# A change to a kernel

A Trainium2 kernel in raw Bass. Each change is traced through the code before it is run; then its result is given, and at the end why.

## The inputs

From the reference program:

~~~python
D_MODEL = 1024
BATCH = 1
SEQ = 256
DEPTH = 2
D_MIX = D_MODEL
CONV_CH = D_MIX // 2
SGU_CH = D_MIX - CONV_CH
CONV_GROUPS = 8
SGU_HEADS = 4
SGU_HEAD_DIM = SGU_CH // SGU_HEADS
CONV_WIDTH = 31
CHUNK = 128
D_IN = 2 * CONV_CH + 2 * SGU_CH
D_FF = 2816
N_EXPERTS = 8
TOP_K = 2
N_DENSE = (DEPTH + 1) // 2
N_MOE = DEPTH // 2
EPS = 1e-6
DEPTH_2 = 1
N_META = 16
BLOCK = 128
PAD = BLOCK - N_META
HEAD_DIM = 64
SB_HEADS = 8
SB_WIDTH = SB_HEADS * HEAD_DIM
SWA_Q_HEADS = 16
SWA_KV_HEADS = 2
SWA_GROUP = SWA_Q_HEADS // SWA_KV_HEADS
SWA_WIDTH = SWA_Q_HEADS * HEAD_DIM
SWA_KV_WIDTH = SWA_KV_HEADS * HEAD_DIM
WINDOW = 128
ROPE_THETA = 10000.0
RMS_EPS = 1e-6
SPLITS = (SB_WIDTH, SB_WIDTH, SB_WIDTH, SWA_WIDTH, SWA_KV_WIDTH, SWA_KV_WIDTH, SB_WIDTH, SWA_WIDTH, D_MODEL, D_MODEL)
IN_COLS = sum(SPLITS)
_drawn_inputs = setup_inputs
def setup_inputs(seed=0):
    out = dict(first_inputs(seed))
    for name, value in second_inputs(seed + 1).items():
        if name != "x":
            out[name + "_2"] = value
    return out
def setup_inputs(seed=0):
    import zlib
    import numpy as np
    out = dict(_drawn_inputs(seed))
    spreads = {}
    factors = {'conv_nb': 3.478,
     'sgu_nb': 3.863,
     'norm_gain_2': 7.977,
     'attn_sinks_2': 8.0,
     'final_norm_gain_2': 2.707}
    for name, (base, spread) in spreads.items():
        noise = np.random.default_rng([zlib.crc32(name.encode()), seed]).standard_normal(out[name].shape)
        drawn = base * np.exp(spread * noise) if base else spread * noise
        out[name] = __import__('jax').numpy.asarray(drawn.astype(out[name].dtype))
    for name, factor in factors.items():
        out[name] = (out[name] * factor).astype(out[name].dtype)
    return out
~~~

## The kernel

This version passes the check below. Parts that the changes do not touch are left out, as marked.

~~~python
import numpy as np
import concourse.bass as bass
from concourse import mybir
F32 = mybir.dt.float32
F32R = mybir.dt.float32r
BF16 = mybir.dt.bfloat16
I32 = mybir.dt.int32
ALU = mybir.AluOpType
ACT = mybir.ActivationFunctionType
AX = mybir.AxisListType
P = 128
T = 256
NB = T // P
D = 1024
KT = D // P
# ... lines 16 to 20 left out
FF = 2816
FT = FF // P
NE = 8
EPS = 1e-6
ITEMS = NE + (2 * T) // (P + 1)
NEG = -1e30
RAWS, SPLITS = 4, 3
RAWSB = 3
# ... lines 29 to 36 stand in the diff
BCH_IN, BCH_SB, BCH_SW, BCH_OUT = 20, 2, 4, 4
Q2W = 320
META = 16
HD = 64
# ... lines 41 to 44 left out
O_SBQ, O_SBK, O_SBV, O_SWQ = 0, 512, 1024, 1536
# ... lines 46 to 49 left out
def constants():
    i = np.arange(P)
    ident = np.eye(P)
    iota = np.tile(i[None, :], (P, 1))
    small = np.concatenate([ident, iota], 1)
# ... lines 55 to 63 left out
    mix = np.concatenate([causal, centre, mean8.reshape(P, -1), spread8.reshape(P, -1)], 1)
    before = (i[:, None] < i[None, :]).astype(float)
    e = np.arange(NE)
    earlier = np.tile((e[None, :] < e[:, None]).astype(float).reshape(1, -1), (P, 1))
    route = np.concatenate([before, np.ones((P, P)), earlier, np.tile(e[None, :], (P, 1))], 1)
# ... lines 69 to 74 left out
    half = HD // 2
    inv = np.float32(10000.0) ** (-np.arange(half, dtype=np.float32) / half)
    def angles(pos):
        a = pos.astype(np.float32)[:, None] * inv.astype(np.float32)[None, :]
        c, s = np.cos(a), np.sin(a)
        return np.concatenate([c, c], 1), np.concatenate([-s, s], 1)
    parts = [upto, -np.ones((P, P)), sbmask, np.concatenate([meta, own], 1), np.concatenate([prev, own], 1)]
# ... lines 82 to 89 stand in the diff
    def nbytes(shape, dt):
        return (int(np.prod(shape[1:])) * size[dt] + 31) // 32 * 32
    def place(name, shape, dt, cursor=None):
        cur = at if cursor is None else cursor
        t = nc.alloc_sbuf_tensor_at(name, list(shape), dt, offset=cur[0])
        cur[0] += nbytes(shape, dt)
        return t
    ring_at = at[0]
    raw = place("raw", [P, RAWS, SLOT], F32)
    high = place("high", [P, SPLITS, SLOT], F32R)
    low = place("low", [P, SPLITS, SLOT], F32R)
# ... lines 101 to 107 left out
    xT_hi = place("xT_hi", [P, KT, T], F32R)
    xT_lo = place("xT_lo", [P, KT, T], F32R)
    gain = place("gain", [P, D], F32)
    small = place("small", [P, 2 * P], F32)
    ident, iota = small[:, 0:P], small[:, P:2 * P]
    eps = place("eps", [P, 1], F32)
# ... lines 114 to 122 stand in the diff
    assert R0 + 56320 <= nc.sbuf_usable_end, (R0, nc.sbuf_usable_end)
    xn = nc.alloc_sbuf_tensor_at("xn", [P, NB, D], F32, offset=R0)
    cur = [R0 + 8192]
# ... lines 126 to 151 left out
    cur = [R0]
# ... lines 153 to 156 left out
    cur = [R0]
    eT_hi = place("eT_hi", [P, FT, P], F32R, cur)
    eT_lo = place("eT_lo", [P, FT, P], F32R, cur)
    eh = place("eh", [P, FF], F32, cur)
# ... lines 161 to 170 stand in the diff
    earlier = croute[:, 2 * P:2 * P + NE * NE].rearrange("p (a b) -> p a b", a=NE)
    number = croute[:, 2 * P + NE * NE:]
    router = place("router", [P, KT, NE], F32, cur)
    router_hi = place("router_hi", [P, KT, NE], F32R, cur)
    router_lo = place("router_lo", [P, KT, NE], F32R, cur)
    assert cur[0] <= nc.sbuf_usable_end
    cur = [R0 + 22528]
# ... lines 178 to 181 left out
    chosen = place("chosen", [P, NB, NE], F32, cur)
    top = place("top", [P, NB], F32, cur)
    share = place("share", [P, NB, NE], F32, cur)
    total = place("total", [P, NB], F32, cur)
    place_in = place("place_in", [P, NB, NE], F32, cur)
    crowd = place("crowd", [P, NE], F32, cur)
    crowds = place("crowds", [P, NE, NE], F32, cur)
# ... lines 189 to 195 stand in the diff
    mT_lo = place("mT_lo", [P, KT, P], F32R, spare)
# ... lines 197 to 200 left out
    cur = [R0]
# ... lines 202 to 221 left out
    cur = [work]
# ... lines 223 to 237 left out
    cur = [gates_at]
# ... lines 239 to 243 left out
    ps = nc.alloc_psum_tensor("ps", [P, 8, 512], F32)
    TP = (4, 5)
    DOWN = (6, 7, 0, 1)
    def f(t):
        return t.bitcast(F32)
    def sem(name):
        return nc.alloc_semaphore(name)
    w_landed = [sem(f"w_landed{s}") for s in range(RAWS)]
    hi_made, lo_made, w_used = sem("hi_made"), sem("lo_made"), sem("w_used")
    wb_landed = [sem(f"wb_landed{s}") for s in range(RAWSB)]
    bhi_made, blo_made, bw_used = sem("bhi_made"), sem("blo_made"), sem("bw_used")
    x_landed = [sem(f"x_landed{b}") for b in range(NB)]
    gain_landed = [sem("gain0_landed"), sem("gain_landed")]
    region_free = sem("region_free")
    small_landed, gain_b_landed = sem("small_landed"), sem("gain_b_landed")
    mix_landed, route_landed, second_landed = sem("mix_landed"), sem("route_landed"), sem("second_landed")
    eps_made = sem("eps_made")
    sumsq_made = [sem(f"sumsq_made{b}") for b in range(NB)]
# ... lines 262 to 281 left out
    router_hi_made, router_lo_made = sem("router_hi_made"), sem("router_lo_made")
# ... lines 283 to 300 stand in the diff
    def mixer_source(l, j):
        if j < 8:
            q, kh = Z_ORDER[j // 2], j % 2
# ... lines 304 to 313 left out
    wg_v = a["moe_wg"].rearrange("l e (t p) n -> (l e) p t n", p=P)
    wu_v = a["moe_wu"].rearrange("l e (t p) n -> (l e) p t n", p=P)
# ... lines 316 to 325 stand in the diff
    def slot_view(ring, s, rows, width, kt=None):
        return ring[:, s, 0:rows * width].rearrange("p (t n) -> p t n", t=rows)
    def load(sp, c, src):
        if c >= RAWS:
            sp.wait_ge(lo_made, c - RAWS + 1)
        rows, width = src.shape[1], src.shape[2]
        sp.dma_start(slot_view(raw, c % RAWS, rows, width), src).then_inc(w_landed[c % RAWS], 16)
    def load_item(sp, i, j, src):
        sp.wait_ge(lo_made, chunk(i, j - RAWS + 1))
        rows, width = src.shape[1], src.shape[2]
# ... lines 336 to 360 left out
    def three(out, xh, xl, wh, wl, first, last):
        nc.tensor.matmul(out, xh, wh, start=first, stop=False)
        nc.tensor.matmul(out, xh, wl, start=False, stop=False)
        return nc.tensor.matmul(out, xl, wh, start=False, stop=last)
    def row_product(hT, lT, tiles, s, acc_of, blocks, first, last, rings=None, done=None):
        hr, lr = rings or (high, low)
        wh, wl = (slot_view(r, s, len(tiles), D) for r in (hr, lr))
# ... lines 368 to 380 left out
        for n, t in enumerate(tiles):
            for b in range(blocks):
# ... lines 383 to 393 stand in the diff
    xm_landed, meta_sum, meta_std, meta_made = sem("xm_landed"), sem("meta_sum"), sem("meta_std"), sem("meta_made")
# ... lines 395 to 414 left out
    META_TILES = {1: (192, 320, 0), 2: (0, 320, 128), 3: (0, 320, 448), 4: (0, 256, 768), 8: (0, 256, 1024)}
    META_ORDER = sorted(META_TILES)
    SBO, SWO = O_SBQ, O_SWQ
# ... lines 418 to 433 left out
    def second_loads(sp, n_items):
# ... lines 435 to 438 left out
        for c in range(BCH_IN + BCH_SB + BCH_SW + BCH_OUT):
# ... lines 440 to 448 left out
            sp.dma_start(slot_view(rawb, c % RAWSB, src.shape[1], src.shape[2]), src).then_inc(wb_landed[c % RAWSB], 16)
        for b in range(NB):
            sp.wait_ge(xn_made, 2 * NORMS - 1 + b)
# ... lines 452 to 460 stand in the diff
        pool.wait_ge(second_landed, 32)
        pool.tensor_copy(sbm[:, :], csec[:, 2 * P:3 * P]).then_inc(masks_made, 1)
        pool.tensor_copy(swm[:, :, :], csec[:, 3 * P:7 * P].rearrange("p (b n) -> p b n", b=NB)).then_inc(masks_made, 1)
        pool.tensor_copy(identb[:, :], ident).then_inc(masks_made, 1)
    def second_scalar(act, n_items, prepare, norm_std, xt_high):
        steps = [0]
        def step(ins):
            steps[0] += 1
            ins.then_inc(act_steps, 1)
            act.wait_ge(act_steps, steps[0])
        made = [0]
        def high_upto(c):
            while made[0] <= min(c, 29):
                c1 = made[0]
                act.wait_ge(wb_landed[c1 % RAWSB], 16 * (c1 // RAWSB + 1))
                if c1 >= SPLITS:
                    act.wait_ge(bw_used, c1 - SPLITS + 1)
                n = words_b(c1)
# ... lines 479 to 485 stand in the diff
        nc.scalar.activation(xm_junk[:, :], xm[:, :], ACT.Square, accum_out=meta_s[:, 0:1]).then_inc(meta_sum, 1)
        act.wait_ge(meta_sum, 1)
        nc.scalar.activation(meta_s[:, 1:2], meta_s[:, 0:1], ACT.Sqrt, bias=eps[0:META, 0:1], scale=1.0 / D).then_inc(meta_std, 1)
# ... lines 489 to 614 left out
    def second_vector(dve, n_items, step, norm_sum, norm_apply, xt_low):
        made = [0]
        def low_upto(c):
            while made[0] <= min(c, 29):
                c1 = made[0]
                dve.wait_ge(bhi_made, c1 + 1)
                n = words_b(c1)
# ... lines 622 to 628 stand in the diff
        dve.wait_ge(meta_std, 1)
        dve.wait_ge(gain_b_landed, 16)
        step(nc.vector.reciprocal(meta_s[:, 2:3], meta_s[:, 1:2]))
        nc.vector.scalar_tensor_tensor(xm[:, :], xm[:, :], meta_s[:, 2:3], gain_b[0:META, :], ALU.mult, ALU.mult).then_inc(meta_made, 1)
# ... lines 633 to 651 left out
        half = HD // 2
# ... lines 653 to 1021 left out
    with nc.Block() as block:
        @block.sync
        def _(sp):
            for b in range(NB):
                sp.dma_start(x[:, b, :], a["x"][0, b * P:b * P + P, :]).then_inc(x_landed[b], 16)
            sp.dma_start(gain[:, :], a["norm_mix"][0:1, :].to_broadcast([P, D])).then_inc(gain_landed[0], 16)
            sp.dma_start(small[:, :], a["c_small"]).then_inc(small_landed, 16)
            c = 0
            for l in range(2):
                for j in range(MIX_CHUNKS):
                    load(sp, c, mixer_source(l, j))
                    c += 1
                if l == 0:
# ... lines 1035 to 1045 stand in the diff
            with sp.Fori(NE, ITEMS) as i:
# ... lines 1047 to 1052 stand in the diff
        def _(pool):
            def load_gain(n, src):
                pool.wait_ge(xn_made, 2 * n)
                pool.dma_start(gain[:, :], src.to_broadcast([P, D])).then_inc(gain_landed[1], 16)
            def load_mix(l):
                rows = rows16[:, :]
                pool.dma_start(cmix[:, :], a["c_mix"]).then_inc(mix_landed, 16)
                pool.dma_start(rows[0:4, :], a["sgu_b"][l]).then_inc(mix_landed, 16)
                for n, name in enumerate(("conv_b", "conv_ng", "conv_nb")):
                    pool.dma_start(rows[4 + 4 * n:8 + 4 * n, :], a[name][l].rearrange("(t p) -> t p", p=P)).then_inc(mix_landed, 16)
# ... lines 1063 to 1091 left out
            pool.wait_ge(mix_landed, 16 * 18)
            diagonals(1)
# ... lines 1094 to 1099 stand in the diff
        def _(act):
            made = [0]
# ... lines 1102 to 1217 left out
            for b in range(NB):
                nc.scalar.activation(xn_hi[:, b, :], xn[:, b, :], ACT.Copy).then_inc(xs_hi, 1)
# ... lines 1220 to 1276 stand in the diff
            made = [0]
# ... lines 1278 to 1282 left out
            def step(ins):
                steps[0] += 1
                ins.then_inc(dve_steps, 1)
                dve.wait_ge(dve_steps, steps[0])
# ... lines 1287 to 1323 left out
            def mixer(l):
# ... lines 1325 to 1341 left out
                def conv(first_tap, last_tap):
                    for k in range(first_tap, last_tap):
                        for n, t in enumerate(DVE_TILES, base + len(DVE_TILES) * k):
# ... lines 1345 to 1349 left out
                            else:
                                dve.wait_ge(conv_step, n - len(DVE_TILES) + 1)
                                ins = nc.vector.scalar_tensor_tensor(yT[:, t, :], src, w, yT[:, t, :], ALU.mult, ALU.add)
# ... lines 1353 to 1371 left out
                for b in range(NB):
                    dve.wait_ge(sp_filled, 2 * l + b + 1)
                    dve.wait_ge(u_made, 2 * l + b + 1)
                    for hh in range(SH):
                        part = u[:, b, hh * P:hh * P + P]
                        ins = nc.vector.scalar_tensor_tensor(part, ps[:, b, hh * P:hh * P + P], cols[:, hh:hh + 1], part,
# ... lines 1378 to 1393 left out
                for m in range(2):
                    dve.wait_ge(rb_filled, 2 * l + m + 1)
                    dve.wait_ge(yc_made, 2 * l + m + 1)
                    nc.vector.tensor_tensor(yT[:, 2 * m:2 * m + 2, :], yT[:, 2 * m:2 * m + 2, :],
                                            ps[:, 3 - m, :].rearrange("p (t n) -> p t n", t=2), ALU.mult).then_inc(yn_made, 1)
                for m in range(2):
                    dve.wait_ge(cat_hi, 4 * l + 3 + m)
                    nc.vector.tensor_tensor(xT_lo[:, 2 * m:2 * m + 2, :], sq[:, 2 * m:2 * m + 2, :],
# ... lines 1402 to 1407 stand in the diff
                dve.wait_ge(x_landed[b], 16)
                norm_apply(0, xn, b)
# ... lines 1410 to 1415 left out
            for j in range(FFN_CHUNKS):
                low_upto(c0 + min(j + 2, FFN_CHUNKS + 1))
                if j < 16 and j % 2 == 1:
                    q = j // 2
                    for b in range(NB):
                        dve.wait_ge(w_used, MIX_CHUNKS + 2 * q + 2)
                        dve.wait_ge(silu_made, 2 * q + b + 1)
                        part = h[:, b, (q % 4) * TW:(q % 4) * TW + TW]
# ... lines 1424 to 1456 left out
            step(nc.vector.tensor_tensor(share[:, :, :], share[:, :, :],
                                         total[:, :].rearrange("p (b o) -> p b o", o=1).to_broadcast([P, NB, NE]), ALU.mult))
            dve.wait_ge(places_ready, 1)
            step(nc.vector.scalar_tensor_tensor(place_in[:, :, :], ps[:, 1, 0:NB * NE].rearrange("p (b e) -> p b e", b=NB), 1.0,
# ... lines 1461 to 1554 stand in the diff
                item(i, low_item)
            dve.wait_ge(routed, 1)
            n_items = dve.value_load(plan[0:1, 3:4], min_val=NE - 1, max_val=ITEMS - 1) + 1
# ... lines 1558 to 1567 stand in the diff
            def norm_transposes(n, tn, b):
# ... lines 1569 to 1728 left out
            nc.tensor.matmul(ps[:, 1, NE:2 * NE], before, chosen[:, 1, :], start=True, stop=False)
            nc.tensor.matmul(ps[:, 1, NE:2 * NE], ones, chosen[:, 0, :], start=False, stop=True)
            nc.tensor.matmul(ps[:, 1, 2 * NE:3 * NE], ones, chosen[:, 0, :], start=True, stop=False)
# ... lines 1732 to 1804 stand in the diff
            pe.wait_ge(routed, 1)
            n_items = pe.value_load(plan[0:1, 3:4], min_val=NE - 1, max_val=ITEMS - 1) + 1
# ... lines 1807 to 1815 stand in the diff
        "meta_tokens_2", "norm_gain_2", "w_in_2", "w_branch_sb_2", "w_branch_swa_2", "w_out_2", "attn_sinks_2",
# ... lines 1817 to 1831 left out
~~~

## The check

Each version is built for the chip and then run in the instruction-level simulator with its race detector on. The run must end, and the outputs must be finite and agree with the reference within bounds. A version can fail by a data race, a semaphore race, a deadlock, NaN or inf, wrong values, a read of memory that it has not written, or a refusal by the build. The simulator fills memory that was never written with NaN and refuses most reads of bytes that still belong to an earlier tile.

## Change 1, to the kernel above

~~~diff
--- before.py
+++ after.py
@@ -29,8 +29,10 @@
 SLOT = 3072
 MIX_CHUNKS = 12
 FFN_CHUNKS = 24
-GW = 704
 TW = 352
+HALF = FF // 2
+HT = FT // 2
+PIECES = ((0, 512), (512, 1024), (1024, HALF))
 LAYER_CHUNKS = MIX_CHUNKS + FFN_CHUNKS
 MOE0 = LAYER_CHUNKS + MIX_CHUNKS
 SLOTB = 2560
@@ -82,8 +84,9 @@
     for pos in (META + i, META + P + i, i):
         parts += angles(pos)
     second = np.concatenate(parts, 1)
+    zero = np.zeros((1, D))
     return {k: np.ascontiguousarray(v, dtype=np.float32) for k, v in
-            dict(c_small=small, c_mix=mix, c_route=route, c_second=second).items()}
+            dict(c_small=small, c_mix=mix, c_route=route, c_second=second, c_zero=zero).items()}
 def model_program(nc, a, out):
     at = [((nc.sbuf_base + 63) // 64) * 64]
     size = {F32: 4, F32R: 4, I32: 4, BF16: 2}
@@ -114,9 +117,9 @@
     sumsq = place("sumsq", [P, NB], F32)
     std = place("std", [P, NB], F32)
     rstd = place("rstd", [P, NB], F32)
-    items = place("items", [P, ITEMS + 1, 4], F32)
-    now = place("now", [P, 2], F32)
-    gates_now = place("gates_now", [P, 2], F32)
+    row_of = place("row_of", [P, 2, NB], F32)
+    row_idx = place("row_idx", [P, 2, NB], I32)
+    row_gate = place("row_gate", [P, 2, NB], F32)
     unused = place("unused", [P, 24], F32)
     plan = place("plan", [P, 4], I32)
     R0 = at[0]
@@ -161,10 +164,19 @@
     xn_hi = place("xn_hi", [P, NB, D], F32R, cur)
     xn_lo = place("xn_lo", [P, NB, D], F32R, cur)
     pick = place("pick", [P, NB, P], F32R, cur)
-    drop = place("drop", [P, NB, P], F32R, cur)
     assert cur[0] <= nc.sbuf_usable_end, cur
-    xe_hi, eo_hi = (xT_hi[:, 4 * n:4 * n + 4, :].rearrange("p a b -> p (a b)") for n in range(2))
-    xe_lo, eo_lo = (xT_lo[:, 4 * n:4 * n + 4, :].rearrange("p a b -> p (a b)") for n in range(2))
+    xe_hi = xT_hi[:, 0:4, :].rearrange("p a b -> p (a b)")
+    xe_lo = xT_lo[:, 0:4, :].rearrange("p a b -> p (a b)")
+    cur = [R0 + 33792]
+    second_at = [cur[0]]
+    xg = place("xg", [P, D], F32, cur)
+    eo = place("eo", [P, D], F32, cur)
+    y_first = place("y_first", [P, NB, D], F32, cur)
+    y_second = place("y_second", [P, NB, D], F32, second_at)
+    assert cur[0] <= nc.sbuf_usable_end, cur
+    xs = nc.dram_tensor("xs", ((ITEMS + 1) * P, D), F32, kind="Internal").ap()
+    ys = nc.dram_tensor("ys", (ITEMS * P, D), F32, kind="Internal").ap()
+    xs_v, ys_v = (t.rearrange("(i p) n -> i p n", p=P) for t in (xs, ys))
     cur = [nc.sbuf_usable_end // 32 * 32 - 2112]
     croute = place("croute", [P, 2 * P + NE * NE + NE], F32, cur)
     before, ones = croute[:, 0:P], croute[:, P:2 * P]
@@ -189,7 +201,11 @@
     crowd_at = place("crowd_at", [P, NE], F32, cur)
     which = place("which", [P, 3, NE], F32, cur)
     planf = place("planf", [P, 4], F32, cur)
-    dots = place("dots", [P, 3, 5, NE], F32, cur)
+    dots = place("dots", [P, 3, NE], F32, cur)
+    over = place("over", [P, NB, NE], F32, cur)
+    shift = place("shift", [P, NE], F32, cur)
+    dest = place("dest", [P, NB, NE], F32, cur)
+    same = place("same", [P, NB, NE], F32, cur)
     assert cur[0] <= R0 + 22528 + 11264, cur
     meta_kv = place("meta_kv", [P, 1280], F32, spare)
     mT_hi = place("mT_hi", [P, KT, P], F32R, spare)
@@ -283,18 +299,26 @@
     logits_ready, logit_made, expo_made = sem("logits_ready"), sem("logit_made"), sem("expo_made")
     chosen_made, places_ready, routed = sem("chosen_made"), sem("places_ready"), sem("routed")
     xs_hi, xs_lo = sem("xs_hi"), sem("xs_lo")
-    now_made, pick_made = sem("now_made"), sem("pick_made")
+    pick_made, rows_made = sem("pick_made"), sem("rows_made")
+    g0_filled, g0_hi, g0_freed = sem("g0_filled"), sem("g0_hi"), sem("g0_freed")
+    xs_zero, xs_landed, xg_landed = sem("xs_zero"), sem("xs_landed"), sem("xg_landed")
+    eo_made, eo_landed, y_landed, moe_added = sem("eo_made"), sem("eo_landed"), sem("y_landed"), sem("moe_added")
     tp_filled, tp_hi, tp_freed = sem("tp_filled"), sem("tp_hi"), sem("tp_freed")
     esilu_made, emult_made = sem("esilu_made"), sem("emult_made")
-    eo_hi_made, eo_lo_made = sem("eo_hi_made"), sem("eo_lo_made")
     Z_ORDER = (1, 0, 3, 2)
     DVE_TILES = (0, 1, 3)
     PE_TILE = 2
     OUT_ROWS = (4, 6, 0, 2)
     def down_tiles(d):
         return range(3 * d, min(3 * d + 3, FT))
+    def half_tiles(d):
+        first = HT * (d // 4) + 3 * (d % 4)
+        return range(first, min(first + 3, HT * (d // 4 + 1)))
     def words(c):
-        j = (c - MOE0) % FFN_CHUNKS if c >= MOE0 else c % LAYER_CHUNKS - MIX_CHUNKS
+        if c >= MOE0:
+            j = (c - MOE0) % FFN_CHUNKS
+            return 2 * HALF if j < 16 else D * len(half_tiles(j - 16))
+        j = c % LAYER_CHUNKS - MIX_CHUNKS
         if j < 0:
             return 2048
         return 8 * TW if j < 16 else D * len(down_tiles(j - 16))
@@ -316,10 +340,11 @@
     wd_v = a["moe_wd"].rearrange("l e (t p) n -> (l e) p t n", p=P)
     def expert_source(e, j):
         if j < 16:
-            g, kh = j // 4, j % 2
-            w = wg_v if j % 4 < 2 else wu_v
-            return w[e, :, 4 * kh:4 * kh + 4, g * GW:g * GW + GW]
-        t = down_tiles(j - 16)
+            g, k = j // 4, 2 * (j % 4)
+            w = wg_v if g % 2 == 0 else wu_v
+            first = HALF * (g // 2)
+            return w[e, :, k:k + 2, first:first + HALF]
+        t = half_tiles(j - 16)
         return wd_v[e, :, t[0]:t[-1] + 1, :]
     def chunk(i, j):
         return MOE0 + FFN_CHUNKS * i + j
@@ -383,11 +408,12 @@
                 mm = products(n, t, b)
         return mm
     BATCHES = ((0, 4), (4, 8), (8, 11), (11, 15), (15, 19), (19, 22))
-    BATCH_GROUPS = (1, 2, 2, 3, 4, 4)
-    GATHER_AFTER = {19: (0, 1), 21: (2, 3)}
-    AFTER_T = {6: 0, 9: 1, 10: 2, 13: 3, 17: 4, 18: 5}
+    BATCH_BANKS = (6, 7, 6, 0, 1, 0)
+    FILLS = 8
+    X_AFTER = {20: (0, 1), 21: (1, 0)}
+    AFTER_T = {9: 0, 10: 1, 11: 2, 17: 3, 18: 4, 19: 5}
     def fill_no(i, pos):
-        return 16 * i + pos
+        return FILLS * i + pos
     def batch_of(tile):
         return next(n for n, (lo, hi) in enumerate(BATCHES) if lo <= tile < hi)
     NORMS = 7
@@ -452,9 +478,9 @@
             sp.dma_start(out[0, b * P:b * P + P, :], xn[:, b, :]).then_inc(out_written, 16)
         sp.wait_ge(out_written, 32)
     def second_small_loads(pool):
-        pool.wait_ge(region_free, 1)
         pool.memset(f(mT_hi[:, :, :]), 0.0).then_inc(mt_zero, 1)
         pool.memset(f(mT_lo[:, :, :]), 0.0).then_inc(mt_zero, 1)
+        pool.wait_ge(region_free, 1)
         pool.memset(sbkTm[:, :, :, :], 0.0).then_inc(mt_zero, 1)
         pool.dma_start(csec[:, :], a["c_second"]).then_inc(second_landed, 16)
         pool.dma_start(sinks[:, :], a["attn_sinks_2"][0:1, :].to_broadcast([P, SWH])).then_inc(second_landed, 16)
@@ -479,7 +505,7 @@
                 nc.scalar.activation(highb[:, c1 % SPLITS, 0:n], rawb[:, c1 % RAWSB, 0:n], ACT.Copy).then_inc(bhi_made, 1)
                 made[0] += 1
         prepare(ACT.Sqrt)
-        act.wait_ge(tp_freed, fill_no(n_items, 4))
+        act.wait_ge(moe_added, 3)
         norm_std(4, 0)
         norm_std(4, 1)
         act.wait_ge(xm_landed, 16)
@@ -622,7 +648,7 @@
                 nc.vector.tensor_tensor(lowb[:, c1 % SPLITS, 0:n], rawb[:, c1 % RAWSB, 0:n], f(highb[:, c1 % SPLITS, 0:n]),
                                         ALU.subtract).then_inc(blo_made, 1)
                 made[0] += 1
-        dve.wait_ge(tp_freed, fill_no(n_items, 4))
+        dve.wait_ge(moe_added, 4)
         norm_sum(4)
         norm_apply(4, x, 0)
         norm_apply(4, x, 1)
@@ -1035,11 +1061,26 @@
                     for j in range(FFN_CHUNKS):
                         load(sp, c, ffn_source(j))
                         c += 1
+                        if j in (7, 11, 15):
+                            k = 4 * (j // 4 - 1)
+                            rows = xs[k * P:(k + 4) * P, :]
+                            sp.dma_start(rows, a["c_zero"][0:1, :].to_broadcast([4 * P, D])).then_inc(xs_zero, 16)
+            def load_tokens(i):
+                if isinstance(i, int):
+                    sp.wait_ge(xs_landed, 16 * 2 * NB)
+                    sp.wait_ge(g0_filled, 4)
+                else:
+                    sp.wait_ge(tp_filled, fill_no(i, 0))
+                sp.dma_start(xg[:, :], xs_v[i + 1, :, :]).then_inc(xg_landed, 16)
             for j in range(FFN_CHUNKS):
+                if j == 12:
+                    load_tokens(0)
                 load(sp, c, expert_source(0, j))
                 c += 1
             with sp.Fori(1, NE) as i:
                 for j in range(FFN_CHUNKS):
+                    if j == 12:
+                        load_tokens(i)
                     load_item(sp, i, j, expert_source(i, j))
             sp.wait_ge(routed, 1)
             n_items = sp.value_load(plan[0:1, 3:4], min_val=NE - 1, max_val=ITEMS - 1) + 1
@@ -1047,6 +1088,8 @@
                 with sp.If(i < n_items):
                     e = sp.value_load(plan[0:1, bass.ds(i - NE, 1)], min_val=0, max_val=NE - 1)
                     for j in range(FFN_CHUNKS):
+                        if j == 12:
+                            load_tokens(i)
                         load_item(sp, i, j, expert_source(e, j))
             second_loads(sp, n_items)
         @block.gpsimd
@@ -1094,6 +1137,24 @@
             sgu_gain(1)
             load_gain(3, a["norm_ffn"][1:2, :])
             load_gain(4, a["norm_final"].rearrange("(o d) -> o d", o=1))
+            pool.wait_ge(rows_made, 1)
+            pool.wait_ge(xs_zero, 48)
+            for r in range(2):
+                for b in range(NB):
+                    pool.indirect_dma_start(xs, bass.IndirectOffsetOnAxis(row_idx[:, r, b:b + 1], 0), xn[:, b, :],
+                                            None).then_inc(xs_landed, 16)
+            pool.wait_ge(routed, 1)
+            n_items = pool.value_load(plan[0:1, 3:4], min_val=NE - 1, max_val=ITEMS - 1) + 1
+            for r, y in enumerate((y_first, y_second)):
+                pool.wait_ge(eo_landed, 16 * (n_items + r))
+                if r == 0:
+                    pool.wait_ge(g0_filled, 4)
+                else:
+                    pool.wait_ge(tp_filled, fill_no(n_items, 0))
+                    pool.wait_ge(y_landed, 16 * NB)
+                for b in range(NB):
+                    pool.indirect_dma_start(y[:, b, :], None, ys,
+                                            bass.IndirectOffsetOnAxis(row_idx[:, r, b:b + 1], 0)).then_inc(y_landed, 16)
             second_small_loads(pool)
             load_gain(5, a["final_norm_gain_2"].rearrange("(o d) -> o d", o=1))
         @block.scalar
@@ -1220,57 +1281,63 @@
             prepare(ACT.Exp)
             act.wait_ge(logit_made, 1)
             nc.scalar.activation(share[:, :, :], share[:, :, :], ACT.Exp).then_inc(expo_made, 1)
-            def gathered_high(fill, p):
-                act.wait_ge(tp_filled, fill + 1)
-                nc.scalar.activation(xe_hi[:, p * 2 * P:(p + 1) * 2 * P], ps[:, TP[p % 2], 0:2 * P], ACT.Copy).then_inc(tp_hi, 1)
-            def item(i, mh, finish):
+            def item(i, mh):
                 first = isinstance(i, int)
                 if not first:
                     mh(i, 0)
                     mh(i, 1)
-                if not first:
                     finish(i)
                 mh(i, 2)
                 for j in range(3, FFN_CHUNKS + 2):
                     if j < FFN_CHUNKS:
                         mh(i, j)
                     c = j - 2
-                    if c < 16 and c % 4 == 1:
-                        g = c // 4
+                    if c in (3, 11):
+                        half = c // 8
                         act.wait_ge(w_used, chunk(i, c) + 1)
-                        if first and g == 0:
+                        if first and half == 0:
                             act.wait_ge(routed, 1)
-                        for t in range(2):
-                            nc.scalar.activation(eh[:, g * GW + t * TW:g * GW + t * TW + TW], ps[:, t, 0:TW],
+                        for t, (lo, hi) in enumerate(PIECES):
+                            nc.scalar.activation(eh[:, half * HALF + lo:half * HALF + hi], ps[:, t, 0:hi - lo],
                                                  ACT.Silu).then_inc(esilu_made, 1)
                     if c in AFTER_T:
                         n = AFTER_T[c]
                         lo, hi = BATCHES[n]
-                        act.wait_ge(tp_filled, fill_no(i, 6 + n) + 1)
+                        act.wait_ge(tp_filled, fill_no(i, n) + 1)
+                        if first and n == 0:
+                            act.wait_ge(xs_landed, 16 * 2 * NB)
                         nc.scalar.activation(eT_hi[:, lo:hi, :].rearrange("p t n -> p (t n)"),
-                                             ps[:, TP[n % 2], 0:(hi - lo) * P], ACT.Copy).then_inc(tp_hi, 1)
-                    for p in GATHER_AFTER.get(c, ()):
-                        gathered_high(fill_no(i, 12 + p), p)
-            def finish(i):
+                                             ps[:, BATCH_BANKS[n], 0:(hi - lo) * P], ACT.Copy).then_inc(tp_hi, 1)
+                    if c in X_AFTER:
+                        part, bank = X_AFTER[c]
+                        act.wait_ge(tp_filled, fill_no(i, 6 + part) + 1)
+                        nc.scalar.activation(xe_hi[:, part * 4 * P:(part + 1) * 4 * P], ps[:, bank, :], ACT.Copy).then_inc(tp_hi, 1)
+            def finish(i, last=False):
                 act.wait_ge(w_used, chunk(i, 0))
+                act.wait_ge(eo_landed, 16 * i)
+                if last:
+                    act.wait_ge(y_landed, 16 * NB)
                 for half in range(2):
-                    nc.scalar.activation(eo_hi[:, half * 512:half * 512 + 512], ps[:, 6 + half, :], ACT.Copy).then_inc(eo_hi_made, 1)
+                    nc.scalar.activation(eo[:, half * 512:half * 512 + 512], ps[:, 6 + half, :], ACT.Copy).then_inc(eo_made, 1)
+                act.wait_ge(eo_made, 2 * i)
+                act.dma_start(ys_v[i - 1, :, :], eo[:, :]).then_inc(eo_landed, 16)
             def static_high(i, j):
                 if chunk(0, j) >= made[0]:
                     high_upto(chunk(0, j))
             def high_item(i, j):
                 make_high_item(act, i, j)
             for p in range(4):
-                gathered_high(p, p)
-            item(0, static_high, finish)
+                act.wait_ge(g0_filled, p + 1)
+                nc.scalar.activation(xe_hi[:, p * 2 * P:(p + 1) * 2 * P], ps[:, TP[p % 2], 0:2 * P], ACT.Copy).then_inc(g0_hi, 1)
+            item(0, static_high)
             with act.Fori(1, NE) as i:
-                item(i, high_item, finish)
+                item(i, high_item)
             act.wait_ge(routed, 1)
             n_items = act.value_load(plan[0:1, 3:4], min_val=NE - 1, max_val=ITEMS - 1) + 1
             with act.Fori(NE, ITEMS) as i:
                 with act.If(i < n_items):
-                    item(i, high_item, finish)
-            finish(n_items)
+                    item(i, high_item)
+            finish(n_items, last=True)
             second_scalar(act, n_items, prepare, norm_std, xt_high)
         @block.vector
         def _(dve):
@@ -1402,6 +1469,7 @@
                                             f(xT_hi[:, 2 * m:2 * m + 2, :]), ALU.subtract).then_inc(cat_lo, 1)
                 low_upto(c0 + MIX_CHUNKS)
             nc.vector.memset(eps[:, :], EPS).then_inc(eps_made, 1)
+            nc.vector.memset(row_of[:, :, :], 0.0).then_inc(eo_landed, 16)
             dve.wait_ge(x_landed[1], 16)
             norm_sum(0)
             for b in range(NB):
@@ -1461,94 +1529,75 @@
                                                 chosen[:, :, :], ALU.add, ALU.mult))
             step(nc.vector.tensor_scalar(place_in[:, :, :], place_in[:, :, :], -1.0, None, ALU.add))
             step(nc.vector.tensor_scalar(crowd[:, :], ps[:, 1, NB * NE:(NB + 1) * NE], P + 0.5, None, ALU.is_gt))
-            for b in range(NB):
-                step(nc.vector.tensor_copy(items[:, 0:NE, b], place_in[:, b, :]))
-                step(nc.vector.tensor_copy(items[:, 0:NE, 2 + b], share[:, b, :]))
-            def add_scattered(pos, half):
-                for b in range(NB):
-                    part = x[:, b, half * 512:half * 512 + 512]
-                    dve.wait_ge(tp_filled, pos + b + 1)
-                    nc.vector.scalar_tensor_tensor(part, ps[:, TP[b], :], gates_now[:, b:b + 1], part, ALU.mult,
-                                                   ALU.add).then_inc(tp_freed, 1)
-            def finish(i):
-                for half in range(2):
-                    dve.wait_ge(eo_hi_made, 2 * i + half - 1)
-                    nc.vector.tensor_tensor(eo_lo[:, half * 512:half * 512 + 512], ps[:, 6 + half, :],
-                                            f(eo_hi[:, half * 512:half * 512 + 512]), ALU.subtract).then_inc(eo_lo_made, 1)
-            def select(i):
-                row = items[:, i:i + 1, :] if isinstance(i, int) else items[:, bass.ds(i, 1), :]
-                nc.vector.tensor_copy(now[:, :], row[:, 0, 0:2]).then_inc(now_made, 1)
-                dve.wait_ge(now_made, 2 * i + 1)
-                for b in range(NB):
-                    nc.vector.tensor_scalar(pick[:, b, :], iota, now[:, b:b + 1], None, ALU.is_equal).then_inc(pick_made, 1)
-            def gathered_low(i, p):
-                dve.wait_ge(tp_hi, 10 * i + p + 1)
-                nc.vector.tensor_copy(xe_lo[:, p * 2 * P:(p + 1) * 2 * P], ps[:, TP[p % 2], 2 * P:4 * P]).then_inc(tp_freed, 1)
             def item(i, ml):
                 first = isinstance(i, int)
-                row = items[:, i:i + 1, :] if first else items[:, bass.ds(i, 1), :]
                 ml(i, 0)
                 ml(i, 1)
-                if not first:
-                    finish(i)
                 ml(i, 2)
                 for j in range(3, FFN_CHUNKS + 2):
                     if j < FFN_CHUNKS:
                         ml(i, j)
                     c = j - 2
-                    if c < 16 and c % 4 == 3:
-                        g = c // 4
+                    if c in (7, 15):
+                        half = c // 8
                         dve.wait_ge(w_used, chunk(i, c) + 1)
-                        for t in range(2):
-                            dve.wait_ge(esilu_made, 8 * i + 2 * g + t + 1)
-                            part = eh[:, g * GW + t * TW:g * GW + t * TW + TW]
-                            nc.vector.tensor_tensor(part, part, ps[:, 2 + t, 0:TW], ALU.mult).then_inc(emult_made, 1)
-                    if c == 3 and not first:
-                        add_scattered(fill_no(i, 0), 0)
-                    if c == 4 and not first:
-                        add_scattered(fill_no(i, 2), 1)
-                    if c == 4:
-                        if not first:
-                            dve.wait_ge(tp_freed, fill_no(i, 3) + 1)
-                        nc.vector.tensor_copy(gates_now[:, :], row[:, 0, 2:4]).then_inc(now_made, 1)
-                        dve.wait_ge(now_made, 2 * i + 2)
-                    if c == 5:
-                        for b in range(NB):
-                            dve.wait_ge(tp_filled, fill_no(i, 4 + b) + 1)
-                            nc.vector.tensor_copy(drop[:, b, :], ps[:, TP[b], 0:P]).then_inc(tp_freed, 1)
+                        for t, (lo, hi) in enumerate(PIECES):
+                            dve.wait_ge(esilu_made, 6 * i + 3 * half + t + 1)
+                            part = eh[:, half * HALF + lo:half * HALF + hi]
+                            nc.vector.tensor_tensor(part, part, ps[:, 3 + t, 0:hi - lo], ALU.mult).then_inc(emult_made, 1)
                     if c in AFTER_T:
                         n = AFTER_T[c]
                         lo, hi = BATCHES[n]
-                        dve.wait_ge(tp_hi, 10 * i + 4 + n + 1)
-                        nc.vector.tensor_tensor(eT_lo[:, lo:hi, :].rearrange("p t n -> p (t n)"), ps[:, TP[n % 2], 0:(hi - lo) * P],
+                        dve.wait_ge(tp_hi, fill_no(i, n) + 1)
+                        nc.vector.tensor_tensor(eT_lo[:, lo:hi, :].rearrange("p t n -> p (t n)"),
+                                                ps[:, BATCH_BANKS[n], 0:(hi - lo) * P],
                                                 f(eT_hi[:, lo:hi, :]).rearrange("p t n -> p (t n)"),
                                                 ALU.subtract).then_inc(tp_freed, 1)
-                    if c == 16:
-                        select(i + 1)
-                    for p in GATHER_AFTER.get(c, ()):
-                        gathered_low(i + 1, p)
+                    if c in X_AFTER:
+                        part, bank = X_AFTER[c]
+                        dve.wait_ge(tp_hi, fill_no(i, 6 + part) + 1)
+                        words = slice(part * 4 * P, (part + 1) * 4 * P)
+                        nc.vector.tensor_tensor(xe_lo[:, words], ps[:, bank, :], f(xe_hi[:, words]), ALU.subtract).then_inc(tp_freed, 1)
             def static_low(i, j):
                 if chunk(0, j) >= made[0]:
                     low_upto(chunk(0, j))
             def low_item(i, j):
                 make_low_item(dve, i, j)
-            select(0)
+            for b in range(NB):
+                nc.vector.tensor_scalar(pick[:, b, :], iota, place_in[:, b, 0:1], None, ALU.is_equal).then_inc(pick_made, 1)
             for p in range(4):
-                gathered_low(0, p)
+                dve.wait_ge(g0_hi, p + 1)
+                nc.vector.tensor_copy(xe_lo[:, p * 2 * P:(p + 1) * 2 * P], ps[:, TP[p % 2], 2 * P:4 * P]).then_inc(g0_freed, 1)
+            def experts(row):
+                return row.rearrange("p (o e) -> p o e", o=1).to_broadcast([P, NB, NE])
+            def tokens(column):
+                return column.rearrange("p (b o) -> p b o", o=1).to_broadcast([P, NB, NE])
             step(nc.vector.tensor_tensor(crowds[:, :, :], crowd[:, :].rearrange("p (o e) -> p o e", o=1).to_broadcast([P, NE, NE]),
                                          earlier, ALU.mult))
             step(nc.vector.tensor_reduce(crowd_at[:, :], crowds[:, :, :], AX.X, ALU.add))
+            step(nc.vector.tensor_tensor(shift[:, :], crowd_at[:, :], number, ALU.subtract))
+            step(nc.vector.tensor_scalar(shift[:, :], shift[:, :], float(P), float(P * (NE - 1)), ALU.mult, ALU.add))
+            step(nc.vector.tensor_scalar(over[:, :, :], place_in[:, :, :], P - 0.5, None, ALU.is_gt))
+            step(nc.vector.tensor_tensor(dest[:, :, :], over[:, :, :], experts(shift[:, :]), ALU.mult))
+            step(nc.vector.tensor_tensor(dest[:, :, :], dest[:, :, :], place_in[:, :, :], ALU.add))
+            step(nc.vector.tensor_scalar(shift[:, :], number, float(P), 1.0, ALU.mult, ALU.add))
+            step(nc.vector.tensor_tensor(dest[:, :, :], dest[:, :, :], experts(shift[:, :]), ALU.add))
+            step(nc.vector.tensor_tensor(dest[:, :, :], dest[:, :, :], chosen[:, :, :], ALU.mult))
+            step(nc.vector.tensor_reduce(row_of[:, 1, :], dest[:, :, :], AX.X, ALU.max))
+            step(nc.vector.tensor_reduce(row_of[:, 0, :], dest[:, :, :], AX.X, ALU.add))
+            step(nc.vector.tensor_tensor(row_of[:, 0, :], row_of[:, 0, :], row_of[:, 1, :], ALU.subtract))
+            for r in range(2):
+                step(nc.vector.tensor_tensor(same[:, :, :], dest[:, :, :], tokens(row_of[:, r, :]), ALU.is_equal))
+                step(nc.vector.tensor_tensor(same[:, :, :], same[:, :, :], share[:, :, :], ALU.mult))
+                step(nc.vector.tensor_reduce(row_gate[:, r, :], same[:, :, :], AX.X, ALU.add))
+            step(nc.vector.tensor_scalar(row_of[:, :, :], row_of[:, :, :], -1.0, None, ALU.add))
+            nc.vector.tensor_copy(row_idx[:, :, :], row_of[:, :, :]).then_inc(rows_made, 1)
             for k in range(ITEMS - NE):
                 step(nc.vector.scalar_tensor_tensor(which[:, k, :], crowd_at[:, :], float(k), crowd[:, :], ALU.is_equal, ALU.mult))
-                for n, row in enumerate((place_in[:, 0, :], place_in[:, 1, :], share[:, 0, :], share[:, 1, :])):
-                    step(nc.vector.tensor_tensor_reduce(out=dots[:, k, n, :], in0=which[:, k, :], in1=row, scale=1.0, scalar=0.0,
-                                                        op0=ALU.mult, op1=ALU.add, accum_out=items[:, NE + k, n:n + 1]))
-                step(nc.vector.tensor_tensor_reduce(out=dots[:, k, 4, :], in0=which[:, k, :], in1=number, scale=1.0, scalar=0.0,
+                step(nc.vector.tensor_tensor_reduce(out=dots[:, k, :], in0=which[:, k, :], in1=number, scale=1.0, scalar=0.0,
                                                     op0=ALU.mult, op1=ALU.add, accum_out=planf[:, k:k + 1]))
-            step(nc.vector.tensor_scalar(items[:, NE:ITEMS, 0:NB], items[:, NE:ITEMS, 0:NB], -float(P), None, ALU.add))
             step(nc.vector.tensor_reduce(planf[:, 3:4], crowd[:, :], AX.X, ALU.add))
             step(nc.vector.tensor_scalar(planf[:, 3:4], planf[:, 3:4], float(NE - 1), None, ALU.add))
-            step(nc.vector.memset(items[:, ITEMS, :], -1.0))
             nc.vector.tensor_copy(plan[:, :], planf[:, :]).then_inc(routed, 1)
             item(0, static_low)
             with dve.Fori(1, NE) as i:
@@ -1558,10 +1607,13 @@
             with dve.Fori(NE, ITEMS) as i:
                 with dve.If(i < n_items):
                     item(i, low_item)
-            finish(n_items)
+            for r, y in enumerate((y_first, y_second)):
+                for b in range(NB):
+                    dve.wait_ge(y_landed, 16 * (NB * r + b + 1))
+                    nc.vector.scalar_tensor_tensor(x[:, b, :], y[:, b, :], row_gate[:, r, b:b + 1], x[:, b, :], ALU.mult,
+                                                   ALU.add).then_inc(moe_added, 1)
+                dve.wait_ge(moe_added, NB * (r + 1))
             nc.vector.memset(one[:, :], 1.0).then_inc(region_free, 1)
-            add_scattered(fill_no(n_items, 0), 0)
-            add_scattered(fill_no(n_items, 2), 1)
             second_vector(dve, n_items, step, norm_sum, norm_apply, xt_low)
         @block.tensor
         def _(pe):
@@ -1732,73 +1784,72 @@
             nc.tensor.matmul(ps[:, 1, 2 * NE:3 * NE], ones, chosen[:, 1, :], start=False, stop=True).then_inc(places_ready, 1)
             keep_warm(3, 36)
             pe.wait_ge(xs_lo, 2)
-            def scatter(first_fill, half):
-                c = slice(half * 512, half * 512 + 512)
-                for b in range(NB):
-                    pe.wait_ge(tp_freed, first_fill + b - 1)
-                    nc.tensor.matmul(ps[:, TP[b], :], drop[:, b, :], eo_hi[:, c], start=True, stop=False)
-                    nc.tensor.matmul(ps[:, TP[b], :], drop[:, b, :], eo_lo[:, c], start=False, stop=True).then_inc(tp_filled, 1)
-            def gather(fill, p):
-                if not isinstance(fill, int) or fill >= 2:
-                    pe.wait_ge(tp_freed, fill - 1)
+            def gather(p):
+                if p >= 2:
+                    pe.wait_ge(g0_freed, p - 1)
                 for part, base in ((xn_hi, 0), (xn_lo, 2 * P)):
                     for kk in range(2):
                         k = 2 * p + kk
                         for b in range(NB):
                             mm = nc.tensor.matmul(ps[:, TP[p % 2], base + kk * P:base + kk * P + P],
                                                   part[:, b, k * P:k * P + P], pick[:, b, :], start=(b == 0), stop=(b == 1))
+                mm.then_inc(g0_filled, 1)
+            def token_tiles(i, part, bank):
+                pe.wait_ge(xg_landed, 16 * (i + 1))
+                pe.wait_ge(tp_freed, fill_no(i, 5 + part))
+                for kk in range(4):
+                    k = 4 * part + kk
+                    mm = nc.tensor.transpose(ps[:, bank, kk * P:kk * P + P], xg[:, k * P:k * P + P], ident)
                 mm.then_inc(tp_filled, 1)
             def item(i):
                 first = isinstance(i, int)
                 for j in range(16):
-                    g, up, kh = j // 4, j % 4 // 2, j % 2
+                    g, up, half = j // 4, j // 4 % 2, j // 8
                     pe.wait_ge(lo_made, chunk(i, j) + 1)
                     if j == 0:
-                        pe.wait_ge(tp_freed, 4 if first else fill_no(i, 0))
-                    if kh == 0 and not (first and g == 0):
-                        pe.wait_ge(emult_made if up else esilu_made, 8 * i + 2 * g)
-                    wh, wl = (slot_view(r, j % SPLITS, 4, GW) for r in (high, low))
-                    for k in range(4):
-                        kt = 4 * kh + k
-                        for t in range(2):
-                            c = slice(t * TW, t * TW + TW)
-                            mm = three(ps[:, 2 * up + t, 0:TW], xe_hi[:, kt * P:kt * P + P], xe_lo[:, kt * P:kt * P + P],
-                                       wh[:, k, c], wl[:, k, c], kt == 0, kt == KT - 1)
+                        if first:
+                            pe.wait_ge(g0_freed, 4)
+                        else:
+                            pe.wait_ge(tp_freed, fill_no(i, 0))
+                    if j == 4 and not first:
+                        pe.wait_ge(emult_made, 6 * i)
+                    if j == 8:
+                        pe.wait_ge(esilu_made, 6 * i + 3)
+                    if j == 12:
+                        pe.wait_ge(emult_made, 6 * i + 3)
+                    wh, wl = (slot_view(r, j % SPLITS, 2, HALF) for r in (high, low))
+                    for k in range(2):
+                        kt = 2 * (j % 4) + k
+                        for t, (lo, hi) in enumerate(PIECES):
+                            mm = three(ps[:, 3 * up + t, 0:hi - lo], xe_hi[:, kt * P:kt * P + P], xe_lo[:, kt * P:kt * P + P],
+                                       wh[:, k, lo:hi], wl[:, k, lo:hi], kt == 0, kt == KT - 1)
                     mm.then_inc(w_used, 1)
-                    if j == 3 and not first:
-                        pe.wait_ge(eo_lo_made, 2 * i)
-                        scatter(fill_no(i, 0), 0)
-                    if j == 4 and not first:
-                        scatter(fill_no(i, 2), 1)
-                    if j == 5:
-                        for b in range(NB):
-                            pe.wait_ge(tp_freed, fill_no(i, 4 + b) - 1)
-                            nc.tensor.transpose(ps[:, TP[b], 0:P], f(pick[:, b, :]), ident).then_inc(tp_filled, 1)
                     hidden_transposes(i, j)
                 for d in range(8):
                     j = 16 + d
-                    tiles = down_tiles(d)
+                    tiles = half_tiles(d)
                     pe.wait_ge(lo_made, chunk(i, j) + 1)
-                    pe.wait_ge(tp_freed, fill_no(i, 6 + batch_of(tiles[-1])) + 1)
+                    pe.wait_ge(tp_freed, fill_no(i, max(batch_of(tiles[-1]), 2)) + 1)
                     row_product(eT_hi, eT_lo, tiles, j % SPLITS, lambda b, half: 6 + half, 1, d == 0,
                                 d == 7).then_inc(w_used, 1)
                     hidden_transposes(i, j)
-                    if j in GATHER_AFTER:
-                        pe.wait_ge(pick_made, 2 * i + 4)
-                        for p in GATHER_AFTER[j]:
-                            gather(fill_no(i, 12 + p), p)
+                    if j in X_AFTER:
+                        token_tiles(i, *X_AFTER[j])
             def hidden_transposes(i, j):
                 if j in AFTER_T:
                     n = AFTER_T[j]
                     lo, hi = BATCHES[n]
-                    pe.wait_ge(emult_made, 8 * i + 2 * BATCH_GROUPS[n])
-                    pe.wait_ge(tp_freed, fill_no(i, 6 + n) - 1)
+                    pe.wait_ge(emult_made, 6 * i + n + 1)
+                    if n < 2 and not isinstance(i, int):
+                        pe.wait_ge(eo_made, 2 * i)
+                    if n in (2, 5):
+                        pe.wait_ge(tp_freed, fill_no(i, n) - 1)
                     for t in range(lo, hi):
-                        mm = nc.tensor.transpose(ps[:, TP[n % 2], (t - lo) * P:(t - lo + 1) * P], eh[:, t * P:t * P + P], ident)
+                        mm = nc.tensor.transpose(ps[:, BATCH_BANKS[n], (t - lo) * P:(t - lo + 1) * P], eh[:, t * P:t * P + P], ident)
                     mm.then_inc(tp_filled, 1)
             pe.wait_ge(pick_made, 2)
             for p in range(4):
-                gather(p, p)
+                gather(p)
             item(0)
             with pe.Fori(1, NE) as i:
                 item(i)
@@ -1807,9 +1858,6 @@
             with pe.Fori(NE, ITEMS) as i:
                 with pe.If(i < n_items):
                     item(i)
-            pe.wait_ge(eo_lo_made, 2 * n_items)
-            scatter(fill_no(n_items, 0), 0)
-            scatter(fill_no(n_items, 2), 1)
             second_tensor(pe, n_items, norm_transposes)
 _INS = ["x", "norm_mix", "w_in", "conv_w", "conv_b", "conv_ng", "conv_nb", "sgu_ng", "sgu_nb", "sgu_w", "sgu_b", "w_out",
         "norm_ffn", "ffn_wg", "ffn_wu", "ffn_wd", "moe_router", "moe_wg", "moe_wu", "moe_wd", "norm_final",
~~~

### Trace

1. Hunks in order.
- Header: `GW` goes; `HALF`=1408, `HT`=11 and `PIECES` (512, 512, 384) arrive.
- Constants: `c_zero` [1,1024].
- Small buffers: `items`, `now`, `gates_now` become `row_of`, `row_idx`, `row_gate`.
- Region: `drop` goes; `xg`, `eo`, `y_first`, `y_second`, and DRAM `xs`, `ys` arrive. Routing scratch gains `over`, `shift`, `dest`, `same`.
- Semaphores: `g0_*`, `xs_*`, `xg_landed`, `eo_made`, `eo_landed`, `y_landed`, `moe_added`, `rows_made`.
- Chunk sources, `BATCH_BANKS`, `FILLS`=8, `X_AFTER`, `AFTER_T`.
- Second layer: two memsets precede `region_free`; starts wait on `moe_added`.
- Sync queue: zeroing and `load_tokens`. Pool: row scatter and gather. Scalar, vector and tensor items are rewritten.

2. Chunk sizes. Gate and up chunks are [P,2,1408] = 2816 words, and down chunks at most 3*1024 = 3072, so both fit `SLOT`. `half_tiles` gives 0-2, 3-5, 6-8, 9-10, 11-13, 14-16, 17-19, 20-21. All 22 tiles appear once. Each piece needs at most 512 fp32, one bank.

3. Space. `xg` is R0+33792..37888, `eo` ..41984, `y_first` ..50176, and `y_second` is 33792..41984. `pick` begins at R0+50176 and is untouched. These overlay `xn_hi` (33792..41984) and `xn_lo` (..50176). Can `xg` be filled while gather 0 still reads `xn_hi`? `load_tokens(0)` waits `g0_filled` 4, the last gather. `y_first` waits for the same count. `eo` is first written at `finish(1)`, after all of item 0's products.

4. Source `xn` at R0..R0+8192 lies under `eT_hi`. Item 0's first write there is preceded by `act.wait_ge(xs_landed, 16 * 2 * NB)`, 64, the full total of the four scatters. Later batches follow on the scalar queue. `eT_lo` begins at R0+11264, clear of `xn`.

5. Row arithmetic. `place_in` is -1 or a 0-based place. For an ordinary choice `dest` = place+128e+1. For an overflow, shift = 128(crowd_at-e)+128*7, so `dest` = place+128(7+crowd_at)+1. With place 128 and crowd_at 0 that is 1025, row 1024, item 8 row 0. The sum less the max is the smaller row. Subtracting 1 gives the index. Two choices have different experts and so different items, which makes rows unique in one scatter; the Trainium skill (DMA page) demands that uniqueness.

6. Zeroing: j=7, 11, 15 gives k=0, 4, 8, so rows 0..1535. `xs` has 12*128 = 1536 rows. Pool waits `xs_zero` 48, the complete total. The look-ahead load `xs_v[i + 1]` reaches at most index 11. It is in bounds and written. How `c_zero` enters the argument list stands in left-out lines.

7. PSUM, item i. Gate half 0 uses banks 0-2 at j=0..3 and up half 0 banks 3-5 at j=4..7. At j=8 the wait is `esilu_made` 6i+3, at j=12 `emult_made` 6i+3. Both match three pieces per half. Transposes: n=0 bank 6, n=1 bank 7, n=2 bank 6 after `tp_freed` 8i+1, n=3 bank 0 after `emult_made` 6i+4, n=4 bank 1 after 6i+5, n=5 bank 0 after freed 8i+4. Token tiles use bank 1 after 8i+5 and bank 0 after 8i+6. Each wait covers the bank's previous reader.

8. Banks 6 and 7 also hold the previous item's result. For n<2 in later items the tensor queue waits `eo_made` 2i, which `finish(i)` completes. The down product at d=0 waits 8i+3, so batches 0, 1 and 2 have left. At d=6, tiles 17-19 wait for batch 5 (8i+6), already transposed at j=19. No cycle appears. Next item's j=0 waits `tp_freed` 8i, all eight fills of the previous one.

9. Token loads: for item i, `tp_filled` 8i says the earlier tiles have been read from `xg`. The consumer waits `xg_landed` 16(i+1). Only one load is in flight, so the count is unambiguous.

10. `eo_landed` starts at 16 from the `row_of` memset. `finish(1)` waits 16, its store gives 32, and `finish(2)` waits 32. One store is in flight at a time. After `finish(n_items-1)` the count is 16*n_items, pool's r=0 threshold. Does r=0 need the last item? The smaller row is never in the last item, by step 5. The last `finish` waits `y_landed` 32 before storing, and pool's r=1 waits 16(n_items+1). This closes without deadlock. `y_second` over `xg` waits `tp_filled` 8*n_items.

11. The return gathers. Pool issues, without a wait between b=0 and b=1:
`pool.indirect_dma_start(y[:, b, :], None, ys, ...).then_inc(y_landed, 16)`.
Vector then does `dve.wait_ge(y_landed, 16 * (NB * r + b + 1))` and reads `y[:, b, :]`. For r=0, b=0 the threshold is 16, while two transfers, each worth 16, are in flight on the one semaphore. Can 16 be met by a mixture? The Trainium skill's DMA page says each of 16 engines posts its own +1, that nothing orders DMAs across them, and that two in-flight DMAs sharing a semaphore can pass the earlier threshold too soon. For example nine from b=0 and seven from b=1 make 16, with seven engines' share of `y_first[:, 0, :]` missing. The same occurs for r=1 at 48, because both r=1 gathers are issued together.

12. Does anything else order that read? The vector queue's preceding wait is for `plan` and item work; no other semaphore comes from the gather. For r=1, `moe_added` 2 orders only vector's own updates. The b=1 thresholds 32 and 64 are full totals and sound. Pool issue order is not completion order. The question ends in a fault: different increments can satisfy the wait. The kernel elsewhere gives each buffer its own semaphore (`x_landed[b]`, `w_landed[s]`) or waits for the complete total.

13. Remaining places. The `mT_hi` and `mT_lo` memsets now precede `region_free`. By then the last `eo` store has landed but vector may be reading `y_second`. Where `spare` lies is left out, so this stays open. `act.wait_ge(moe_added, 3)` precedes `norm_std`, whose own waits are left out. Four scatters write disjoint rows of `xs`; an address-exact check sees no overlap.

14. Weighing. Item banks, row arithmetic and the `eo_landed` handshake hold. The printed code leaves the partial-count waits on `y_landed` at 16 and 48 with two transfers in flight, present on each run as an ambiguous wait. The `spare` placement is a lesser possibility of a data race. The forecast is a semaphore race, first at r=0, b=0.

Verdict before the run: it fails with a semaphore race (chance of passing: 35 in 100).

### Result

The version failed with a semaphore race.

~~~text
SemaphoreRace: DVE (I-3594) waits for semaphore $195 y_landed >= 16, which can be met by Pool (I-918) (incremented it to 16) and also by Pool (I-921) (incremented it to 32): on hardware the wait may pass after either.
~~~

## Trying a fix

Step 11 found this fault: I-3594 is vector's `y_landed` wait at 16, and Pool's I-918 and I-921 are the two r=0 gathers. The same line slips at 48. Waiting for each round's total, 32 then 64, leaves no mixture.

~~~diff
--- before.py
+++ after.py
@@ -1610,5 +1610,5 @@
             for r, y in enumerate((y_first, y_second)):
                 for b in range(NB):
-                    dve.wait_ge(y_landed, 16 * (NB * r + b + 1))
+                    dve.wait_ge(y_landed, 16 * NB * (r + 1))
                     nc.vector.scalar_tensor_tensor(x[:, b, :], y[:, b, :], row_gate[:, r, b:b + 1], x[:, b, :], ALU.mult,
                                                    ALU.add).then_inc(moe_added, 1)
~~~

Pool issues the r=1 gathers only after its own wait for 32, so vector's 32 counts exactly the r=0 pair, and 64 is the final total. Pool and scalar never wait on `moe_added` before r=1, so no cycle forms. No space or count changes. The early `mT_hi` and `mT_lo` memsets, placed by a left-out `spare`, and the second layer could still hide a fault. Chance of passing: 83 in 100.

The patched version passed the check.

The patched version passed, which confirms that waiting for 32 and 64 removes the reported race; it was not run on a chip. The patch cures the fault. It gives up one overlap: vector's b=0 add now also waits for the b=1 gather of its round. The forecast's doubt about `spare` and the second layer rested on left-out lines, and the check found no fault there.

## Why change 1 failed

The Trainium skill's DMA page gives the deciding rule: engines finish independently and each posts its own +1, so with two DMAs in flight on one semaphore only their full total says which data has landed. Before the change `add_scattered` read PSUM behind `tp_filled`, counted by matmuls on one queue, with no DMA on the way back. On a chip vector could add stale rows of `y_first` into `x` (not run).

The trace in hindsight. Step 11 decided it: it named the shared semaphore, the early threshold with two gathers in flight, and the repeat in the second round. Step 12 ruled out any other ordering.

One reason in step 5 is wrong. A token's two choices go to different scatters (r=0 and r=1), so their differing items do not make the rows of one scatter unique. Those rows are unique because tokens of one expert have different places, and different experts, or their overflows, have different items.

Recounted: 1536 rows of `xs`, overflow `dest` 1025, `eo_landed` at 16*n_items after `finish(n_items-1)`, and the bank waits of step 7 all hold.

Steps 6 and 13 leave points on left-out lines: the `c_zero` argument, the place of `spare`, and the waits of `norm_std`. The failing message names none of them. The patched version keeps the early `mT_hi` and `mT_lo` memsets and changes none of these places, so its pass shows that the check finds no fault in them; it does not show where `spare` lies.

To carry over. When a change issues several DMAs on one semaphore, check each wait below the total that can be in flight: a partial count does not say which transfer landed, so a buffer read separately needs its own semaphore, or the wait must take the full total, or the later DMA must be ordered after that wait or after the increments that it counts, as Pool's wait for 32 orders the r=1 gathers.
